# A change to a kernel

A Trainium2 kernel in raw Bass. Each change is traced through the code before it is run; then its result is given, and at the end why.

## The inputs

From the reference program:

~~~python
D_MODEL = 2048
BATCH = 1
SEQ = 256
DEPTH = 1
MIX_WIDTH = D_MODEL
HEAD_DIM = 128
ATTN_WIDTH = MIX_WIDTH // 2
ATTN_HEADS = ATTN_WIDTH // HEAD_DIM
POOL_WIDTH = MIX_WIDTH - ATTN_WIDTH
POOL_WINDOWS = (2, 4, 8, 16)
POOL_GROUPS = len(POOL_WINDOWS)
POOL_GROUP_WIDTH = POOL_WIDTH // POOL_GROUPS
IN_WIDTH = 3 * ATTN_WIDTH + POOL_WIDTH
MOBA_BLOCK = 256
MOBA_TOPK = 3
Q_CHUNK = 64
REL_BUCKETS = 32
REL_MAX_DIST = 1024
D_FF = 256 * ((8 * D_MODEL // 3 + 255) // 256)
CONV_WIDTH = 3
EPS = 1e-6
NEG = -1e30
DEPTH_2 = 2
N_META = 16
GRID_W = 64
EPS_2 = 1e-5
N_EVEN = (DEPTH_2 + 1) // 2
N_ODD = DEPTH_2 // 2
SSD_HEAD_DIM = 64
SSD_WIDTH = D_MODEL
SSD_HEADS = SSD_WIDTH // SSD_HEAD_DIM
SSD_GROUPS = 8
SSD_STATE = 128
SSD_GN = SSD_GROUPS * SSD_STATE
SSD_CONV = 5
SSD_CONV_CH = SSD_WIDTH + 2 * SSD_GN
CHUNK = 128
CONV_WIDTH_2 = D_MODEL
CONV_KERNEL = 31
IN_E = sum(IN_E_SIZES)
OUT_E = SSD_WIDTH + CONV_WIDTH_2
NA_HEAD_DIM = 64
NA_WIDTH = D_MODEL
NA_KH = 8
NA_KW = 16
def setup_inputs(seed=0):
    out = dict(first_inputs(seed))
    for name, value in second_inputs(seed + 1).items():
        if name != "x":
            out[name + "_2"] = value
    return out
def setup_inputs(seed=0):
    import zlib
    import numpy as np
    out = dict(_drawn_inputs(seed))
    spreads = {}
    factors = {'attn_norm_g': 3.832,
     'q_norm_g': 8.0,
     'k_norm_g': 8.0,
     'ffn_norm_g': 3.633,
     'conv_b': 7.642,
     'e_norm_g_2': 3.909,
     'e_conv_b_2': 3.938,
     'e_ssd_norm_g_2': 6.029,
     'e_dw_b_2': 8.0,
     'e_ln_g_2': 8.0,
     'e_ln_b_2': 8.0,
     'o_norm_g_2': 8.0,
     'o_rpb_2': 8.0,
     'final_norm_g_2': 22.183,
     'e_D_2': 64.0}
    for name, (base, spread) in spreads.items():
        noise = np.random.default_rng([zlib.crc32(name.encode()), seed]).standard_normal(out[name].shape)
        drawn = base * np.exp(spread * noise) if base else spread * noise
        out[name] = __import__('jax').numpy.asarray(drawn.astype(out[name].dtype))
    for name, factor in factors.items():
        out[name] = (out[name] * factor).astype(out[name].dtype)
    return out
~~~

## The kernel

This version passes the check below. Parts that the changes do not touch are left out, as marked.

~~~python
from contextlib import ExitStack
import concourse.bass as bass
import numpy as np
from concourse import mybir
P = 128
D = 2048
KT = D // P
META = 16
SEQ = 256
TOK = META + SEQ
HEADS = 8
FF = 5632
FT = FF // P
RING = 4
CW = 8 * P
LEAD = 3
EPS1, EPS2 = 1e-6, 1e-5
NEG = -1e30
NPAIR = 16
TAPS = 31
# ... lines 21 to 27 stand in the diff
ALU = mybir.AluOpType
ACT = mybir.ActivationFunctionType
AX = mybir.AxisListType.X
ADD, SUB, MUL, MAX = ALU.add, ALU.subtract, ALU.mult, ALU.max
PHASES = {
    "pin": (4, 4, 2), "qkv": (4, 12, 6), "mix": (8, 4, 2), "up": (44, 4, 2), "down": (8, 12, 2),
    "dt": (1, 4, 1), "xbc": (1, 8, 4), "ssd": (3, 24, 12), "ssd6": (1, 12, 6), "ssd7": (1, 4, 2), "glu": (8, 12, 6), "outa": (4, 8, 4),
    "outb": (8, 4, 2), "na": (16, 8, 4), "naout": (8, 4, 2),
}
def first(phase, what):
    n = 0
    for name, shape in PHASES.items():
        if name == phase:
            return n
        n += shape[0] * shape[what]
    raise KeyError(phase)
VECS = {}
_at = 0
for _name, _n in (("g_attn", 16), ("g_q", 1), ("g_k", 1), ("rel", 8), ("pool_scale", 8),
                  ("g_ffn", 16), ("g_even", 16), ("g_odd", 16), ("g_final", 16),
                  ("g_ssd", 16), ("ffn_conv", FT * 8),
                  ("conv5", 32 * 6), ("conv31", 16 * 32), ("ln_g", 16), ("ln_b", 16), ("d_skip", 16),
                  ("dt_bias", 1), ("a_log", 1)):
    VECS[_name] = (_at, _n)
    _at += _n
# ... lines 53 to 69 left out
def program(nc, io):
    ctx = ExitStack()
    with ctx:
# ... lines 73 to 84 left out
        x = at("x", KT * TOK)
        xhl = at("xhl", 2 * KT * TOK, F32R)
        xh, xl = xhl[:, 0:KT * TOK], xhl[:, KT * TOK:2 * KT * TOK]
        LINES = 3 * 16
        th, tl = xhl[:, LINES:LINES + KT * SEQ], xhl[:, LINES + KT * SEQ:LINES + 2 * KT * SEQ]
# ... lines 90 to 97 left out
        rs = [at(f"rs{n}", TOK) for n in range(2)]
        sq = at("sq", 2 * TOK)
        acc = at("acc", TOK)
        nv = at("nv", TOK)
        nt = at("nt", TOK)
# ... lines 103 to 131 left out
        yah = at("yah", KT * TOK, F32R, Y)
        yal = at("yal", KT * TOK, F32R, Y + 17408)
        zb = at("zb", KT * TOK, F32, Y + 34816)
        uc = at("uc", KT * TOK, F32, Y + 52224)
        ybh = at("ybh", KT * TOK, F32R, Y + 52224)
        ybl = at("ybl", KT * TOK, F32R, Y + 34816)
# ... lines 138 to 156 left out
        za = [nv, nt]
# ... lines 158 to 167 left out
        ohl = at("ohl", LINES + 2 * KT * SEQ, F32R, Y)
        oh, ol = ohl[:, LINES:LINES + KT * SEQ], ohl[:, LINES + KT * SEQ:LINES + 2 * KT * SEQ]
        n0 = Y + 34816
        btr = at("btr", 2 * 192, F32, n0)
        btm = at("btm", 4 * NK, F32, n0 + 3072)
        qt = at("qt", SEQ, F32, n0 + 6144)
        kt_ = at("kt", 4 * 72, F32, n0 + 7168)
        nvt = at("nvt", 2 * NK, F32, n0 + 1536)
        nz = at("nz", SEQ, F32, n0 + 9344)
        nzs = at("nzs", SEQ, F32, n0 + 10368)
        nvr = at("nvr", 4 * P, F32, n0 + 11392)
        nsc = [at(f"nsc{n}", NK, F32, n0 + (13440, 14144, 36864, 37568)[n]) for n in range(4)]
        nps = [at(f"nps{n}", 2 * SEQ, F32, n0 + (15104, 38272)[n]) for n in range(2)]
        nst = at("nst", 12, F32, n0 + 18176)
        nez = at("nez", SEQ, F32, n0 + 18240)
        no = at("no", SEQ, F32, n0 + 19264)
        result = at("result", KT * SEQ, F32, n0 + 20480)
        brow = nc.dram_tensor("bias_row", (HEADS, 384), F32, kind="Internal").ap()
        brows = nc.dram_tensor("bias_rows", (P, HEADS * 384), F32, kind="Internal").ap()
        arows = nc.dram_tensor("decay_rows", (64, TOK), F32, kind="Internal").ap()
        nrows = nc.dram_tensor("rpb_rows", (2 * NPAIR, 7, 64 * P), F32, kind="Internal").ap()
        bank = [ctx.enter_context(nc.psum_tensor(f"bank{n}", [P, 512], F32)) for n in range(8)]
        tapped, peg, pez, psum_l = ([bank[3][:, 0:TOK], bank[4][:, 0:TOK]], bank[5][:, 0:TOK],
                                    bank[6][:, 0:TOK], bank[7][:, 0:TOK])
        pin_bank = [bank[n] for n in (0, 1, 7, 3, 4, 5, 0, 1)]
# ... lines 193 to 198 stand in the diff
                sems[name] = ctx.enter_context(nc.semaphore(name))
            return sems[name]
        for s_ in range(RING):
            sem(f"raw_in{s_}")
        def chunk(phase, i, j):
            return i * PHASES[phase][1] + (first(phase, 1) + j)
        def turn(phase, i, j):
            return i * (PHASES[phase][1] // RING) + (first(phase, 1) + j) // RING
        def tile(phase, i, k):
            return i * PHASES[phase][2] + (first(phase, 2) + k)
        def pbank(phase, k):
            return bank[(first(phase, 2) + k) % 2]
        def wait_chunk_done(eng, phase, i, j):
            eng.wait_ge(sem("chunk_done"), chunk(phase, i, j) + (1 + RING))
        def wait_lo(eng, phase, i, j):
            eng.wait_ge(sem("lo_done"), chunk(phase, i, j) + (1 + RING))
        class Chain:
            def __init__(self, eng, name):
                self.eng, self.sem, self.base = eng, sem(name), 0
                self.begin()
            def begin(self, i=0, per=0, start=0):
                self.i, self.per, self.start, self.k = i, per, start, 0
            def mark(self, ins):
                ins.then_inc(self.sem, 1)
                self.k += 1
# ... lines 224 to 228 left out
            def link(self, ins):
                self.mark(ins)
                self.wait()
            def end(self, n=1):
                assert self.per in (0, self.k), f"{self.k} steps, not {self.per}"
                self.base += n * self.k
                self.begin()
# ... lines 236 to 254 left out
        def _(sp):
            def load(phase, i, j, weights, tiles, k, off, width):
                s = j % RING
                sp.wait_ge(sem("lo_done"), chunk(phase, i, j) + 1)
# ... lines 259 to 261 left out
                sp.dma_start(raw[s][:, 0:width], src[:, off:off + width]).then_inc(sem(f"raw_in{s}"), 16)
            def stream(phase, weights, tiles, per_tile, width=CW, first_tile=0):
# ... lines 264 to 271 left out
                else:
                    with sp.Fori(0, n) as i:
# ... lines 274 to 277 left out
            def x_load(q):
                part = slice(XPARTS[q] * TOK, XPARTS[q + 1] * TOK)
                sp.dma_start(x[:, part], io["x_tok"][:, part]).then_inc(sem(f"x_in{q}"), 16)
            sp.dma_start(raw[0][:, 0:2 * P], io["w_p"][0][:, 0:2 * P]).then_inc(sem("raw_first"), 16)
            x_load(1)
            sp.dma_start(raw[0][:, 2 * P:CW], io["w_p"][0][:, 2 * P:CW]).then_inc(sem("raw_in0"), 16)
# ... lines 284 to 288 left out
            sp.dma_start(onehot[0:33, :], io["c_onehot"][0:33, :]).then_inc(sem("onehot_in"), 16)
            for n in range(4, 10):
                pin_load(n)
            sp.dma_start(ident[:, :], io["c_ident"]).then_inc(sem("consts_in"), 16)
            sp.dma_start(corr[:, :], io["c_corr"]).then_inc(sem("consts_in"), 16)
            for n in range(10, 16):
                pin_load(n)
            for n in range(4):
                for j in range(12):
                    load("qkv", n, j, io["w_qkv"], 6, j // 2, (j % 2) * CW, CW)
                if n == 0:
                    sp.dma_start(vec[:, NFIRST:NVEC], io["vecs"][:, NFIRST:NVEC]).then_inc(sem("vec_in2"), 16)
                if n == 1:
                    for m in range(2):
                        sp.dma_start(poolw[m][:, :], io["w_pool"][m]).then_inc(sem("poolw_in"), 16)
                if n == 2:
                    sp.dma_start(tri[:, :].bitcast(F32), io["c_tri"]).then_inc(sem("mask_in"), 16)
                    sp.dma_start(cmask[:, :], io["c_cmask"]).then_inc(sem("mask_in"), 16)
            for n, half in enumerate((1, 0)):
                for j in range(4):
                    load("mix", n, j, io["w_mix"], 0, j, half * CW, CW)
            with sp.Fori(2, 8) as i:
                for j in range(4):
                    load("mix", i, j, io["w_mix"], 2, j // 2, (j % 2) * CW, CW)
            def rpb_row(n):
                src = bass.AP(tensor=io["rpb"].tensor, offset=(4 + n) * P,
                              ap=[[15 * P, 2 * NPAIR], [0, 64], [1, P]])
                sp.dma_start(nrows[:, n].rearrange("h (q n) -> h q n", q=64),
# ... lines 317 to 326 left out
            stream("ssd", io["w_ssm"], 12, 2, first_tile=4)
            stream("ssd6", io["w_ssm"], 0, 2, first_tile=40)
            stream("ssd7", io["w_ssm"], 0, 2, first_tile=46)
            rpb_row(5)
            stream("glu", io["w_glu"], 6, 2)
            rpb_row(6)
            stream("outa", io["w_outa"], 4, 2)
            stream("outb", io["w_outb"], 2, 2)
            sp.wait_ge(sem("nrows_out"), 16 * 7)
            with sp.Fori(0, NPAIR) as i:
                for j in range(4):
                    load("na", i, j, io["w_na"], 4, j // 2, (j % 2) * CW, CW)
                sp.wait_ge(sem("chunk_done"), chunk("na", 0, 0) + RING)
                sp.wait_ge(sem("btr_free"), i * 2 + 2)
                for h in range(2):
                    for r in range(4):
                        rows = nrows[bass.ds(i * 2 + h, 1), 3 - r:7 - r, 55:55 + 32 * (P - 1)]
                        rows = rows.rearrange("a r (c n) -> c (a r) n", n=P - 1)[:, :, 0:48]
                        sp.dma_start(btr[32 * r:32 * r + 32, 192 * h:192 * h + 192].rearrange(
                            "c (r n) -> c r n", r=4), rows).then_inc(sem("btr_in"), 16)
                for j in range(4, 8):
                    load("na", i, j, io["w_na"], 4, j // 2, (j % 2) * CW, CW)
            for n, (tile_, half) in enumerate(((0, 0), (1, 0), (2, 0), (0, 1), (1, 1), (2, 1), (3, 0), (3, 1))):
                load("naout", n // 4, n % 4, io["w_naout"], 0, tile_, half * CW, CW)
# ... lines 351 to 358 stand in the diff
        @block.gpsimd
        def _(pool):
            pool.sem_inc(sem("btr_free"), 2)
            G = nc.gpsimd
            gch = Chain(pool, "pool_steps")
            def p3(t, lo_, hi_, a0, a1, shift=0):
                return t[:, :].rearrange("p (t n) -> p t n", n=TOK)[:, lo_ - shift:hi_ - shift, a0:a1]
            gch.mark(G.memset(p3(praw, 0, 8, 0, META), 0.0))
            pool.wait_ge(sem("brow_ready"), 1)
            G.dma_start(brow[:, :], browt[0:HEADS, :]).then_inc(sem("brow_out"), 16)
            gch.mark(G.memset(p3(pa, 0, 8, 0, META), 0.0))
            pool.wait_ge(sem("brow_out"), 16)
            G.dma_start(brows[:, :], brow.rearrange("h n -> (h n)").unsqueeze(0).to_broadcast([P, HEADS * 384])
                        ).then_inc(sem("brows_out"), 16)
            gch.mark(G.memset(p3(pb, 2, 8, 0, META, 2), 0.0))
            pool.wait_ge(sem("brows_out"), 16)
            bt = btab[:, :].rearrange("p (h n) -> p h n", h=HEADS)
            G.dma_start(bt[:, :, 0:P], bass.AP(tensor=brows.tensor, offset=255, ap=[
                [HEADS * 384 - 1, P], [384, HEADS], [1, P]])).then_inc(sem("btab_in"), 16)
            G.dma_start(bt[:, :, P:384], bass.AP(tensor=brows.tensor, offset=127, ap=[
                [HEADS * 384 - 1, P], [384, HEADS], [1, SEQ]])).then_inc(sem("btab_in"), 16)
            def window(out, src, lo_, shift, so, ss):
                gch.link(G.tensor_tensor(p3(out, lo_, 8, META, TOK, so), p3(src, lo_, 8, META, TOK, ss),
                                         p3(src, lo_, 8, META - shift, TOK - shift, ss), ADD))
            def mixed(g, src, shift):
                w_ = 2 << g
                edge = p3(src, 2 * g, 2 * g + 2, META, 2 * META, shift)
                gch.link(G.tensor_tensor(
                    edge, edge, corr[:, META * g:META * g + META].unsqueeze(1).to_broadcast([P, 2, META]), MUL))
                mean_, p_ = p3(src, 2 * g, 2 * g + 2, META, TOK, shift), p3(praw, 2 * g, 2 * g + 2, META, TOK)
                gch.link(G.tensor_scalar(mean_, mean_, 1.0 / w_, None, MUL))
                G.tensor_tensor(p_, mean_, p_, SUB).then_inc(sem("mixed_ready"), 1)
# ... lines 391 to 402 left out
            def decay_rows(g, v):
                k, d = divmod(v, 2)
                row = arows[32 * d + 4 * g + 2 * k:32 * d + 4 * g + 2 * k + 2, :]
                row = row.rearrange("h n -> (h n)").unsqueeze(0).to_broadcast([P, 2 * TOK])
                G.dma_start(bc[v][:, :], row).then_inc(sem(f"bc_in{v}"), 16)
            def clamp(g, k):
# ... lines 409 to 411 left out
                for h in range(2):
                    for n, (rows, o, w_) in enumerate(SEGS):
                        c, t0 = n * 64 + 4 * g + 2 * k + h, h * TOK + FROM[0][n]
                        ins = G.tensor_scalar(ef[k][0:rows, h * DW + o:h * DW + o + w_], bc[2 * k][0:rows, t0:t0 + w_],
# ... lines 416 to 418 left out
            for n in range(4):
                G.memset(pad5[n][:, 0:2], 0.0)
                ins = G.memset(pad5[n][:, TOK + 2:TOK + 4], 0.0)
            ins.then_inc(sem("edges_ready"), 1)
            for n in range(2):
                for h in range(2):
                    G.memset(ef[n][:, h * DW + 416:h * DW + 432], 0.0)
                    G.memset(eb[n][:, h * DW + 416:h * DW + 432], 0.0)
                ins = G.memset(xr[n][:, 2 * SEQ:3 * SEQ], 0.0)
            ins.then_inc(sem("borders_ready"), 1)
            pool.wait_ge(sem("acs_ready"), 1)
            G.dma_start(arows[:, :], acs[0:64, :]).then_inc(sem("acs_out"), 16)
# ... lines 431 to 449 left out
            with pool.Fori(0, 8) as i:
                for j in range(12):
                    split("glu", i, j)
            with pool.Fori(0, 4) as i:
                for j in range(8):
                    split("outa", i, j)
            with pool.Fori(0, 8) as i:
                for j in range(4):
                    split("outb", i, j)
            pool.wait_ge(sem("mask_in"), 32)
            pool.wait_ge(sem("btr_in"), 128)
            def by_row(t_, o, from_, n):
                return t_[:, o:o + NK].rearrange("p (r n) -> p r n", r=4)[:, :, from_:from_ + n]
            for h in range(2):
                for b_ in range(2):
                    ins = G.memset(by_row(btm, (2 * h + b_) * NK, (0, NC)[b_], 4), 0.0)
            ins.then_inc(sem("meta_ready"), 1)
            pool.wait_ge(sem("meta_ready"), 1)
            with pool.Fori(0, NPAIR) as i:
                pool.wait_ge(sem("btr_in"), i * 128 + 128)
                pool.wait_ge(sem("btm_free"), i + 1)
                for h in range(2):
                    raw_ = btr[:, 192 * h:192 * h + 192].rearrange("p (r n) -> p r n", r=4)
                    for b_ in range(2):
                        m_ = cmask[:, 4 * NC * b_:4 * NC * (b_ + 1)].rearrange("p (r n) -> p r n", r=4)
# ... lines 475 to 480 stand in the diff
                nc.scalar.add_instruction(mybir.InstLoadActFuncSet(
                    name=nc.get_next_instruction_name(), act_func_set_id=n,
                    engine=mybir.EngineType.Activation, ins=[], outs=[]))
            act.dma_start(vec[:, 0:NFIRST], io["vecs"][:, 0:NFIRST]).then_inc(sem("vec_in"), 16)
            act.dma_start(x[:, 0:XPARTS[1] * TOK], io["x_tok"][:, 0:XPARTS[1] * TOK]).then_inc(sem("x_in0"), 16)
            EXP_LN, SILU, EXP_TANH, SIGMOID = 6, 18, 0, 2
            table(EXP_LN)
            A = nc.scalar
            ch = Chain(act, "act_steps")
            def split(phase, i, j, lead=LEAD):
                s = (j + lead) % RING
                act.wait_ge(sem(f"raw_in{s}"), turn(phase, i, j + lead) * 16 + 16)
                act.wait_ge(sem("chunk_done"), chunk(phase, i, j) + (lead + 1))
                A.copy(whi[s][:, :], raw[s][:, :]).then_inc(sem("hi_done"), 1)
            def evacuated(phase, i, k):
                act.wait_ge(sem("bank_free"), tile(phase, i, k) + 3)
            def gained(i, k):
                A.activation(tok(result, k, i, 2, 0, SEQ, SEQ), tok(x, k, i, 2, META, SEQ), ACT.Identity,
                             scale=vcol("g_final", k, i, 2)).then_inc(sem("gained"), 1)
            def square(src, k, n):
                act.wait_ge(sem("acc_done"), n + 1)
                A.activation(sq[:, k * TOK:k * TOK + TOK], src, ACT.Square).then_inc(sem("sq_done"), 1)
            def norm(n, from_=0):
                e = 0 if n < 2 else 1
                act.wait_ge(sem("ones_ready"), 1)
                act.wait_ge(sem("ss_done"), n + 1)
                A.activation(nt[:, from_:TOK], bank[2][:, from_:TOK], ACT.Ln, scale=1.0 / D,
                             bias=eps[:, e:e + 1]).then_inc(sem("ln_done"), 1)
                act.wait_ge(sem("ln_done"), n + 1)
                A.activation(nt[:, from_:TOK], nt[:, from_:TOK], ACT.Exp, scale=-0.5).then_inc(sem("r0_ready"), 1)
            def gate(out, src, func, ready, scale=1.0):
                A.activation(out, src, func, scale=scale).then_inc(sem(ready), 1)
            def residual(phase, ph):
                def body(i, last=False, begun=False):
                    for j in range(PHASES[phase][1]):
# ... lines 516 to 518 left out
                        if j % half == half - 1:
# ... lines 520 to 522 left out
                            if phase == "naout":
                                gained(i, k)
# ... lines 525 to 538 left out
            def first_hi(j):
                act.wait_ge(sem(f"raw_in{j}"), 16)
                A.copy(whi[j][:, :], raw[j][:, :]).then_inc(sem("hi_done"), 1)
            def scaled_hi(q):
                act.wait_ge(sem(f"x_in{q}"), 16)
                for n in range(XPARTS[q], XPARTS[q + 1]):
                    A.activation(th[:, n * SEQ:n * SEQ + SEQ], x[:, n * TOK + META:n * TOK + TOK], ACT.Identity,
                                 scale=vcol("g_attn", n)).then_inc(sem("xh_ready"), 1)
            def squares(q):
                m = 4 * (q % 2) * TOK
                A.activation(xsq[q // 2][:, m:m + 4 * TOK], x[:, 4 * q * TOK:4 * (q + 1) * TOK],
                             ACT.Square).then_inc(sem("sq_done"), 4)
            act.wait_ge(sem("raw_first"), 16)
            A.copy(whi[0][:, 0:2 * P], raw[0][:, 0:2 * P]).then_inc(sem("hi_first"), 1)
# ... lines 553 to 555 left out
            A.copy(whi[0][:, 2 * P:CW], raw[0][:, 2 * P:CW]).then_inc(sem("hi_done"), 1)
# ... lines 557 to 570 left out
            norm(0)
            split("pin", 1, 1)
            ch.end()
            def probs(h):
                act.wait_ge(sem("sc_ready"), h)
                A.activation(sc[:, 0:P], sc[:, 0:P], ACT.Exp, bias=sm[:, 0:1],
                             accum_out=sm[:, 2:3])
                A.activation(sc[:, P:384], sc[:, P:384], ACT.Exp, bias=sm[:, 1:2],
                             accum_out=sm[:, 3:4]).then_inc(sem("exp_done"), 1)
            def probs_out(h):
                act.wait_ge(sem("pt_done"), h)
                A.copy(pts[:, :], bank[5][:, 0:384]).then_inc(sem("pts_ready"), 1)
            def rsqrt(h):
                act.wait_ge(sem("vq_ready"), h)
                ch.link(A.activation(nq[:, :], vq[:, :], ACT.Ln))
                A.activation(nq[:, :], nq[:, :], ACT.Exp, scale=-0.5).then_inc(sem("r0q"), 1)
            def pool_hi(g):
                act.wait_ge(sem("pool_mm"), g + 1)
                for half in range(2):
                    n = 2 * g + half
                    ins = A.activation(fh[:, (8 + n) * SEQ:(9 + n) * SEQ],
# ... lines 592 to 594 left out
            def qkv(i, before=True, pooled=False):
                for j in range(12):
# ... lines 597 to 601 left out
                    if jj == 4:
                        evacuated("qkv", i, 3 * m + 1)
                        A.activation(sqq[:, :], qk[:, :], ACT.Square).then_inc(sem("sqq_ready"), 1)
# ... lines 605 to 638 left out
            norm(1)
            ch.end()
            table(SILU)
            def up(i, last=False):
                def tap(k):
                    u, c = ((ug, cg), (uv, cv))[k]
                    evacuated("up", i, k)
                    A.activation(c[:, :], u[:, 0:SEQ], ACT.Identity,
# ... lines 647 to 653 left out
                gate(nt[:, 0:SEQ], cg[:, :], ACT.Silu, "eg_up")
# ... lines 655 to 666 left out
            norm(2)
# ... lines 668 to 672 left out
            A.activation(ea[0:64, 0:1], vcol("a_log", rows=64), ACT.Exp)
            A.activation(dtb[0:64, :], dta[0:64, :], ACT.Exp, scale=-1.0).then_inc(sem("dt_exp"), 1)
            def cast(S, j):
                split(S.phase, S.i, S.j + j)
            def tap_x(S, q):
                evacuated(S.phase, S.i, S.k + 2 + q)
                A.activation(c5[q][:, :], pad5[q][:, 0:TOK], ACT.Identity, bias=vslot("conv5", S, 24, 24 + 6 * q + 5),
# ... lines 680 to 683 left out
            def relu(S, k):
# ... lines 685 to 687 left out
                for h in range(2):
                    for n, (rows, o, w_) in enumerate(SEGS):
                        t0 = h * TOK + FROM[1][n]
                        ins = A.activation(eb[k][0:rows, h * DW + o:h * DW + o + w_], bc[2 * k + 1][0:rows, t0:t0 + w_],
# ... lines 692 to 694 left out
            def exps(S, v):
# ... lines 696 to 698 left out
                A.activation(e_[:, :, 0:416], e_[:, :, 0:416], ACT.Exp, scale=(1.0, -1.0)[d])
                A.activation(e_[0:16, :, 416:DW], e_[0:16, :, 416:DW], ACT.Exp,
# ... lines 701 to 777 left out
            for n, S in enumerate(slots(0)):
# ... lines 779 to 805 left out
            norm(3)
            ch.end()
            def deviation(n):
                act.wait_ge(sem("ln_diff"), n + 1)
                act.wait_ge(sem("ln_acc"), n + 1)
                A.activation(lsq[:, n % 2 * TOK:n % 2 * TOK + TOK], uc[:, n * TOK:n * TOK + TOK],
                             ACT.Square).then_inc(sem("ln_sq"), 1)
            def swish(n):
                act.wait_ge(sem("lt_ready"), n + 1)
                A.activation(le[n % 2], lt[n % 2][:, :], ACT.Silu, bias=vcol("ln_b", n),
# ... lines 816 to 819 left out
            for c in range(4, 32):
# ... lines 821 to 823 left out
                if c == 12:
                    norm(4)
# ... lines 826 to 832 left out
            norm(5)
            ch.end()
            def nprobs(i, m):
                act.wait_ge(sem("nsc_ready"), i * 4 + (m - 3))
                A.activation(nsc[m][:, :], nsc[m][:, :], ACT.Exp, bias=nst[:, m:m + 1],
                             accum_out=nst[:, 4 + m:5 + m]).then_inc(sem("nexp_done"), 1)
            def nprobs_out(i, h):
                act.wait_ge(sem("npt_done"), i * 2 + (h - 1))
                A.copy(nps[h][0:NR, :], bank[3 + 2 * h][0:NR, :]).then_inc(sem("nps_ready"), 1)
            def nvalues_in(i):
                act.wait_ge(sem("nvt_done"), i)
                A.copy(nvr[0:NR, :], bank[2][0:NR, :]).then_inc(sem("nvr_ready"), 1)
# ... lines 845 to 853 left out
                    if j == 4:
                        evacuated("na", i, 1)
                        gate(nez[:, :], nz[:, :], ACT.Tanh, "nez_ready", 0.5)
                    if attn and j == 5:
                        nprobs_out(i, 0)
                        nprobs_out(i, 1)
            table(EXP_TANH)
            na(0, False)
            with act.Fori(1, NPAIR) as i:
                na(i, True)
            split("naout", 0, 0)
            nvalues_in(NPAIR)
            split("naout", 0, 1)
            for m in range(4):
                nprobs(NPAIR, m)
            table(EXP_LN)
            split("naout", 0, 2)
            nprobs_out(NPAIR, 0)
            nprobs_out(NPAIR, 1)
            split("naout", 0, 3)
            for n in range(4):
                split("naout", 1, n)
                evacuated("naout", n // 2, n % 2)
                square(tok(x, n % 2, n // 2, 2, 0, TOK), n % 2, 16 * 5 + n)
                gained(n // 2, n % 2)
            residual("naout", 5)
            norm(6, META)
        @block.tensor
        def _(pe):
            T = nc.tensor
            pe.sem_inc(sem("chunk_done"), RING)
            def by_lines(ap):
                if ap.shape[-1] != TOK:
                    return ap
                return bass.AP(tensor=ap.tensor, offset=ap.offset, ap=[ap.ap[0], [4, 4], [16, TOK // 16], [1, 4]])
            def product(phase, i, j, k, mh, ml, kts, width, off, n, start, stop, to=None, done=True):
                if start and phase not in ("pin", "mix", "outa", "naout"):
                    pe.wait_ge(sem("bank_free"), tile(phase, i, k) + 1)
                wait_lo(pe, phase, i, j)
                s, pb_ = j % RING, to if to else pbank(phase, k)
                out = pb_[:, 0:n]
                for n_, kt in enumerate(kts):
                    r, o = kt % (4 if phase == "dt" else 8), kt * width + off
                    wh, wl = whi[s][:, r * P:r * P + P], wlo[s][:, r * P:r * P + P]
                    head, last = start and n_ == 0, stop and n_ == len(kts) - 1
                    to_, xh_, xl_ = (by_lines(a) for a in (out, mh[:, o:o + n], ml[:, o:o + n]))
                    T.matmul(to_, wh, xh_, start=head, stop=False)
                    T.matmul(to_, wh, xl_, start=False, stop=False)
                    ins = T.matmul(to_, wl, xh_, start=False, stop=last)
                if done:
                    ins.then_inc(sem("chunk_done"), 1)
            def ktiles(j, per=2, total=16, size=8):
                return range(j % per * size, min(total, (j % per + 1) * size))
            def stream_x(phase, i, j, off=0, n=TOK):
# ... lines 908 to 910 left out
            def norm(n, cols=TOK):
                T.matmul(bank[2][:, 0:cols], ones[:, :], acc[:, 0:cols], start=True,
                         stop=True).then_inc(sem("ss_done"), 1)
# ... lines 914 to 941 left out
            norm(0)
# ... lines 943 to 972 left out
            def pooling(g):
# ... lines 974 to 976 left out
                for half in range(2):
                    for kc in range(2):
                        o = (g % 2 * 2 + kc) * SEQ + half * P
                        m = (2 * g + kc) * TOK + META
# ... lines 981 to 1007 left out
            def mixing(n, part, kts, out=None, start=False, stop=False, done=True):
                product("mix", part, n, n % 2, fh, fl, kts, SEQ, 0, SEQ, start, stop, out, done)
# ... lines 1010 to 1043 left out
            norm(1)
# ... lines 1045 to 1065 left out
            for j in range(4):
                pe.wait_ge(sem("xs_ready"), 32 + 4 * (j + 1))
                if j == 3:
                    pe.wait_ge(sem("acc_done"), 2 + 48)
                    norm(2)
# ... lines 1071 to 1075 left out
            for d in range(2):
                for n, from_ in enumerate(BLOCKS[d]):
# ... lines 1078 to 1083 left out
            def similarity(S):
                pe.wait_ge(sem("cx_ready"), S.at(4, 2))
                b_, c_ = cx[S.add % 2][0], cx[S.add % 2][1]
                for d in range(2):
                    for n, (rows, o, w_) in enumerate(SEGS):
# ... lines 1089 to 1105 left out
            def outputs(S, v):
# ... lines 1107 to 1111 left out
                for n, (_, o, w_) in enumerate(SEGS):
# ... lines 1113 to 1152 left out
            for n, S in enumerate(slots(0)):
# ... lines 1154 to 1165 left out
            norm(3)
# ... lines 1167 to 1226 left out
            def na(i, attn, more=True):
                for j in range(8):
                    k = j // 2
                    off, n = ((0, TOK), (META, SEQ), (META, SEQ), (0, TOK))[k]
                    if not attn and j < 2:
                        pe.wait_ge(sem("xs_ready"), 48 + 8 * (j + 1))
                    if not attn and j == 2:
                        pe.wait_ge(sem("acc_done"), 2 + 80)
                        norm(5)
# ... lines 1236 to 1277 left out
            def last_products(i, last=False):
                for j in range(4):
                    if j % 2 == 0:
                        pe.wait_ge(sem("bank_free"), tile("naout", i, j // 2) + 1)
                    if last and j == 3:
                        pe.wait_ge(sem("acc_done"), 2 + 95)
                        T.matmul(bank[2][:, META:TOK], ones[:, :], acc[:, META:TOK], start=True, stop=False)
# ... lines 1285 to 1293 left out
            T.matmul(bank[2][:, META:TOK], ones[:, :], sq[:, TOK + META:2 * TOK], start=False,
                     stop=True).then_inc(sem("ss_done"), 1)
        @block.vector
        def _(dve):
# ... lines 1298 to 1312 left out
            def scaled(phase, i, j, k, out, r, n=TOK, roff=0):
# ... lines 1314 to 1316 left out
            def both(src, hi_, lo_, gain):
                ch.link(V.tensor_scalar(hi_, src, gain, None, MUL))
                return V.scalar_tensor_tensor(out=lo_, in0=src, scalar=gain, in1=hi_.bitcast(F32),
                                              op0=MUL, op1=SUB)
            def both_of(src, hi_, lo_):
                ch.link(V.tensor_scalar(hi_, src, 1.0, None, MUL))
                return V.tensor_tensor(lo_, src, hi_.bitcast(F32), SUB)
            def add_square(k, n):
                dve.wait_ge(sem("sq_done"), n + 1)
                dve.wait_ge(sem("acc_done"), n + 2)
                V.tensor_tensor(acc[:, :], acc[:, :], sq[:, k * TOK:k * TOK + TOK],
                                ADD).then_inc(sem("acc_done"), 1)
            def newton(out, var, r0, t):
                ch.link(V.tensor_tensor(t, r0, r0, MUL))
                ch.link(V.scalar_tensor_tensor(out=t, in0=t, scalar=-0.5, in1=var, op0=MUL, op1=MUL))
                ch.link(V.scalar_tensor_tensor(out=out, in0=t, scalar=1.5, in1=r0, op0=ADD, op1=MUL))
            def norm_begin(n, e, from_=0):
                dve.wait_ge(sem("ln_done"), n + 1)
                V.tensor_scalar(nv[:, from_:TOK], bank[2][:, from_:TOK], 1.0 / D, e, MUL,
                                ADD).then_inc(sem("nv_ready"), 1)
            def norm_end(n, out, from_=0):
                dve.wait_ge(sem("nv_ready"), n + 1)
                dve.wait_ge(sem("r0_ready"), n + 1)
                newton(out[:, from_:TOK], nv[:, from_:TOK], nt[:, from_:TOK], acc[:, from_:TOK])
            def norm(n, out, e, from_=0):
                norm_begin(n, e, from_)
                norm_end(n, out, from_)
            V.memset(eps[:, 0:1], EPS1)
            V.memset(eps[:, 1:2], EPS2)
# ... lines 1346 to 1350 left out
            def scaled_lo(q):
                dve.wait_ge(sem(f"x_in{q}"), 16)
                for n in range(XPARTS[q], XPARTS[q + 1]):
                    o = slice(n * SEQ, n * SEQ + SEQ)
                    dve.wait_ge(sem("xh_ready"), n + 1)
                    V.scalar_tensor_tensor(out=tl[:, o], in0=x[:, n * TOK + META:n * TOK + TOK],
                                           scalar=vcol("g_attn", n), in1=th[:, o].bitcast(F32), op0=MUL,
                                           op1=SUB).then_inc(sem("xs_ready"), 1)
            def pin(n):
                wait_chunk_done(dve, "pin", *((1, n) if n < 4 else (n // 2, n % 2 * 2 + 1)))
                freed("pin", n // 2, n % 2, V.tensor_tensor(
                    praw[:, n * TOK + META:n * TOK + TOK], pin_bank[n][:, 0:SEQ], rs[0][:, META:TOK], MUL))
# ... lines 1363 to 1379 left out
            ch.mark(V.tensor_tensor(a_[:, 0:4 * TOK], a_[:, 0:4 * TOK], a_[:, 4 * TOK:8 * TOK], ADD))
            split("pin", 0, 2)
            dve.wait_ge(sem("sq_done"), 16)
            ch.mark(V.tensor_tensor(b_[:, 0:4 * TOK], b_[:, 0:4 * TOK], b_[:, 4 * TOK:8 * TOK], ADD))
            split("pin", 0, 3)
            ch.wait()
            ch.link(V.tensor_tensor(a_[:, 0:4 * TOK], a_[:, 0:4 * TOK], b_[:, 0:4 * TOK], ADD))
            ch.link(V.tensor_tensor(a_[:, 0:2 * TOK], a_[:, 0:2 * TOK], a_[:, 2 * TOK:4 * TOK], ADD))
            V.tensor_tensor(acc[:, :], a_[:, 0:TOK], a_[:, TOK:2 * TOK], ADD).then_inc(sem("acc_done"), 16)
            split("pin", 1, 0)
            norm_begin(0, EPS1)
            dve.wait_ge(sem("brow_done"), 1)
            V.tensor_copy(browt[0:HEADS, :], bank[6][0:HEADS, 0:384]).then_inc(sem("brow_ready"), 1)
            norm_end(0, rs[0])
# ... lines 1394 to 1413 left out
            def softmax_in(h):
# ... lines 1415 to 1419 left out
                ch.link(V.scalar_tensor_tensor(out=sc[:, :], in0=bank[3][:, 0:384],
                                               scalar=float(P) ** -0.5, in1=bias, op0=MUL, op1=ADD))
# ... lines 1422 to 1434 left out
            r0 = rs[0]
# ... lines 1436 to 1446 left out
            def variance(h):
                dve.wait_ge(sem("ssq_done"), h)
                V.tensor_scalar(vq[:, :], bank[2][:, :], 1.0 / P, EPS1, MUL,
                                ADD).then_inc(sem("vq_ready"), 1)
# ... lines 1451 to 1459 left out
            def qkv(i, before=(True, True), pooled=False):
                for m in range(2):
# ... lines 1462 to 1472 left out
                    scaled("qkv", i, 6 * m + 1, 3 * m, qk[:, 0:SEQ], r0, SEQ, META)
# ... lines 1474 to 1481 left out
                    scaled("qkv", i, 6 * m + 3, 3 * m + 1, qk[:, SEQ:512], r0, SEQ, META)
# ... lines 1483 to 1487 left out
                    scaled("qkv", i, 6 * m + 5, 3 * m + 2, vt[:, :], r0, SEQ, META)
# ... lines 1489 to 1509 left out
            def residual(phase, ph, off, n, gain=None):
                ch.link(V.memset(acc[:, :], 0.0))
# ... lines 1512 to 1515 left out
                def landed(i, j, k, from_, ready):
                    wait_chunk_done(dve, phase, ready, j)
                    xt = tok(x, k, i, 2, off, n)
                    freed(phase, i, k, V.tensor_tensor(xt, from_[:, 0:n], xt, ADD))
# ... lines 1520 to 1574 left out
            residual("mix", 1, META, SEQ, "g_ffn")
# ... lines 1576 to 1578 left out
            norm(1, rs[1], EPS1)
            ch.end()
            def taps(u, c, k, i):
                dve.wait_ge(sem("tap_done"), i * 2 + (k + 1))
                ch.link(V.scalar_tensor_tensor(out=c[:, :], in0=u[:, 1:SEQ + 1],
                                               scalar=vcol("ffn_conv", 4 * k + 1, i, 8),
                                               in1=c[:, :], op0=MUL, op1=ADD))
                return V.scalar_tensor_tensor(out=c[:, :], in0=u[:, 2:SEQ + 2],
                                              scalar=vcol("ffn_conv", 4 * k + 2, i, 8),
                                              in1=c[:, :], op0=MUL, op1=ADD)
            def up(i, last=False):
                split("up", i, 1)
                scaled("up", i, 1, 0, ug[:, 2:SEQ + 2], rs[1], SEQ, META)
# ... lines 1592 to 1594 left out
                scaled("up", i, 3, 1, uv[:, 2:SEQ + 2], rs[1], SEQ, META)
# ... lines 1596 to 1601 left out
                ch.link(V.tensor_tensor(cg[:, :], nt[:, 0:SEQ], cv[:, :], MUL))
# ... lines 1603 to 1612 left out
            residual("down", 2, META, SEQ, "g_even")
            split("dt", 0, 0)
            split("dt", 0, 1)
            norm_begin(2, EPS2)
            split("dt", 0, 2)
            norm_end(2, rs[0])
            ch.link(V.memset(acc[:, :], 0.0))
# ... lines 1620 to 1622 left out
            freed("dt", 0, 0, V.tensor_tensor(dtx[H, :], pbank("dt", 0)[H, 0:TOK], rs[0][H, :], MUL))
            ch.link(V.tensor_scalar(dtx[H, :], dtx[H, :], vcol("dt_bias", rows=64), None, ADD))
# ... lines 1625 to 1628 left out
            def series(first, last):
                for n in range(first, last - 1, -1):
                    ch.link(V.scalar_tensor_tensor(out=dtc[H, :], in0=dtc[H, :], scalar=2.0 / (2 * n + 1),
                                                   in1=dtb[H, :], op0=ADD, op1=MUL))
            def dt_ratio():
                dve.wait_ge(sem("dt_exp"), 1)
                ch.link(V.tensor_scalar(dtc[H, :], dtb[H, :], 2.0, None, ADD))
# ... lines 1636 to 1641 left out
            def dt_softplus():
                ch.link(V.scalar_tensor_tensor(out=dtc[H, :], in0=dtc[H, :], scalar=2.0, in1=dta[H, :],
                                               op0=ADD, op1=MUL))
                ch.link(V.scalar_tensor_tensor(out=dtx[H, :], in0=dtx[H, :], scalar=0.0, in1=dtc[H, :],
                                               op0=MAX, op1=ADD))
                ch.link(V.tensor_scalar(dta[H, :], dtx[H, :], ea[H, 0:1], -1.0, MUL, MUL))
            def dt_sums():
                ch.link(V.tensor_tensor_scan(acs[H, :], dta[H, :], dta[H, :], 0.0, ADD, ALU.bypass))
# ... lines 1650 to 1653 left out
            def evac_x(S, q):
                scaled(S.phase, S.i, S.j + 5 + 2 * q, S.k + 2 + q, pad5[q][:, 2:TOK + 2], rs[0])
            def taps_x(S, q):
                dve.wait_ge(sem("c5_begun"), S.at(4, 4 + q + 1))
                for n in range(1, 5):
                    ins = V.scalar_tensor_tensor(out=c5[q][:, :], in0=pad5[q][:, n:n + TOK],
                                                 scalar=vslot("conv5", S, 24, 24 + 6 * q + n), in1=c5[q][:, :],
                                                 op0=MUL, op1=ADD)
# ... lines 1662 to 1671 left out
            def turned(S):
                dve.wait_ge(sem("xt_done"), S.at(1, 1))
                dve.wait_ge(sem("y_done"), S.at(4, 2))
                for d in range(2):
# ... lines 1676 to 1681 left out
                    V.tensor_tensor(
                        xr[d][0:16, 2 * SEQ:3 * SEQ].rearrange("p (h c) -> p h c", h=4),
                        bank[6][0:16, d * SEQ:d * SEQ + SEQ].rearrange("p (h c) -> p h c", h=4),
                        dt_[0:16, 2, :].unsqueeze(2).to_broadcast([16, 4, 64]), MUL)
                    V.tensor_tensor(
                        xr[d][:, 0:2 * SEQ].rearrange("p (n h c) -> p n h c", n=2, h=4),
                        bank[4 + d][:, :].rearrange("p (n h c) -> p n h c", n=2, h=4),
                        dt_[:, 0:2, :].unsqueeze(3).to_broadcast([P, 2, 4, 64]),
                        MUL).then_inc(sem("xr_ready"), 1)
            def weights(S, v):
# ... lines 1692 to 1696 left out
                for rows, o, w_ in ((P, 0, 416), (16, 416, 16)):
                    s_ = cbm[d][0:rows, o:o + w_].unsqueeze(1).to_broadcast([rows, 2, w_])
                    ins = V.tensor_tensor(e_[0:rows, :, o:o + w_], e_[0:rows, :, o:o + w_], s_, MUL)
                ins.then_inc(sem("m_ready"), 1)
            def evac_z(S, k):
                scaled(S.phase, S.i, S.j + 2 * k + 1, S.k + k, za[k][:, :], rs[0])
            def gated(S, k):
                dve.wait_ge(sem("ez_ready"), S.at(2, k + 1))
                dve.wait_ge(sem("y_done"), S.at(4, 2 * k + 4))
                ch.link(V.scalar_tensor_tensor(out=za[k][:, :], in0=cx[S.add % 2][2 + k][:, :],
                                               scalar=vslot("d_skip", S, 2, k),
                                               in1=bank[2 + k][:, 0:TOK], op0=MUL, op1=ADD))
# ... lines 1709 to 1800 left out
            for n, S in enumerate(slots(0)):
# ... lines 1802 to 1815 left out
            with dve.Fori(0, 8) as i:
                ch.begin(i, 2 * (1 + TAPS + 1 + 1 + 1))
                for m in range(2):
                    scaled("glu", i, 6 * m + 1, 3 * m, gt[:, :], rs[0])
                    scaled("glu", i, 6 * m + 3, 3 * m + 1, vt2[:, :], rs[0])
# ... lines 1821 to 1823 left out
                    def tap(n):
# ... lines 1825 to 1827 left out
                        if n == 0:
                            ins = V.tensor_scalar(out, src, c, vcol("conv31", 32 * m + TAPS, i, 64),
                                                  MUL, ADD)
                        elif n == 1:
                            ins = V.tensor_scalar(out, src, c, None, MUL)
                        else:
                            ch.wait(back=1)
                            ins = V.scalar_tensor_tensor(out=out, in0=src, scalar=c, in1=acc_, op0=MUL,
                                                         op1=ADD)
# ... lines 1837 to 1839 left out
                    scaled("glu", i, 6 * m + 5, 3 * m + 2, zt[:, :], rs[0])
# ... lines 1841 to 1843 left out
                    ch.link(V.tensor_tensor(uct, tapped[0], c31[:, :], ADD))
                    ch.link(V.tensor_tensor(psum_l, psum_l, uct, ADD))
# ... lines 1846 to 1853 left out
            def summed(n):
                dve.wait_ge(sem("ln_sq"), n + 1)
                dve.wait_ge(sem("ln_acc"), n + 2)
                V.tensor_tensor(squares, squares, lsq[:, n % 2 * TOK:n % 2 * TOK + TOK],
                                ADD).then_inc(sem("ln_acc"), 1)
            def added(n):
# ... lines 1860 to 1863 left out
                V.tensor_tensor(xt, xt, out, ADD).then_inc(sem("bank_free"), 1)
# ... lines 1865 to 1875 left out
            norm(3, ars, EPS2)
# ... lines 1877 to 1892 left out
            norm(4, lrs, EPS2)
# ... lines 1894 to 1904 left out
            norm(5, rs[1], EPS2)
            rv, rq = nv, nt
            ch.mark(V.tensor_scalar(rv[:, :], rs[1][:, :], 0.5, None, MUL))
            ch.link(V.tensor_scalar(rq[:, :], rs[1][:, :], 0.125, None, MUL))
            ch.end()
            def nsoft_in(i, m):
# ... lines 1911 to 1915 left out
                ins = V.tensor_tensor(nsc[m][:, :], bank[3 + m][:, 0:NK], btm[:, o:o + NK], ADD)
# ... lines 1917 to 1938 left out
            def pair_gate(i):
                dve.wait_ge(sem("nez_ready"), i)
                ch.link(V.scalar_tensor_tensor(out=nzs[:, :], in0=nez[:, :], scalar=1.0, in1=nz[:, :],
                                               op0=ADD, op1=MUL))
            r1 = rs[1]
            def view(ap, dims):
                return bass.AP(tensor=ap.tensor, offset=ap.offset, ap=[ap.ap[0]] + dims)
            def keyed(i, j, k, to, r_):
# ... lines 1947 to 1953 left out
                V.tensor_tensor(view(to[:, 0:META], meta), view(from_[:, 0:META], twice), view(r_[:, 0:META], twice), MUL)
                freed("na", i, k, V.tensor_tensor(view(to[:, 4:TOK], rows), view(from_[:, META:TOK], dims),
                                                  view(r_[:, META:TOK], dims), MUL))
            def na(i, attn, more=True):
# ... lines 1958 to 1975 left out
                scaled("na", i, 3, 1, nz[:, :], r1, SEQ, META)
                split("na", i, 4)
                split("na", i, 5)
                wait_chunk_done(dve, "na", i, 5)
                freed("na", i, 2, V.tensor_tensor(by_blocks(qt[:, :]), by_rows(pbank("na", 2)[:, 0:SEQ]),
                                                  by_rows(rq[:, META:TOK]), MUL))
                split("na", i, 6)
                split("na", i, 7)
                keyed(i, 7, 3, kt_, r1)
            na(0, False)
            na(1, True, False)
            ch.end()
            with dve.Fori(2, NPAIR) as i:
                ch.begin(i, 10, 2)
                na(i, True)
            ch.end(NPAIR - 2)
            split("naout", 0, 0)
            for m in range(4):
                nsoft_in(NPAIR, m)
            split("naout", 0, 1)
            for m in range(4):
                nsoft_out(NPAIR, m)
            pair_out(NPAIR, 1)
            pair_gate(NPAIR)
            split("naout", 0, 2)
            split("naout", 0, 3)
# ... lines 2002 to 2014 stand in the diff
    if order is not None:
        t = t[order]
    return np.ascontiguousarray(t).reshape(-1, P, k)
def _cols(a):
    if a.ndim == 1:
        return a.reshape(-1, P).T
    return a.reshape(a.shape[0], -1, P).transpose(2, 1, 0)
def _rows(a):
    out = np.zeros((P, a.shape[1]), a.dtype)
    out[:a.shape[0]] = a
    return out
def _layout(i):
    f = np.float32
    w_in, e_in, o_in = i["w_in"][0], i["e_w_in_2"][0], i["o_w_in_2"][0]
    w_up, n = i["w_up"][0], np.arange
    x_all = np.concatenate([i["meta_tokens_2"], i["x"][0]], axis=0)
    conv = np.concatenate([i["conv_w"][0], i["conv_b"]], axis=0)
    conv = _cols(conv).reshape(P, 2, FT, 4).transpose(0, 2, 1, 3)
    c5 = _cols(np.concatenate([i["e_conv_w_2"][0], i["e_conv_b_2"]], axis=0))
    by_group = np.stack([16 + n(8), 24 + n(8), 2 * n(8), 2 * n(8) + 1], axis=1)
    c5 = c5.reshape(P, 32, 6)[:, by_group.reshape(-1)]
    c31 = _cols(np.concatenate([i["e_dw_w_2"][0], i["e_dw_b_2"]], axis=0))
    rel = _rows(np.concatenate([i["rel_bias"].T, np.ones((1, HEADS), f)], axis=0))
    parts = {
        "g_attn": _cols(i["attn_norm_g"][0]), "g_ffn": _cols(i["ffn_norm_g"][0]),
# ... lines 2040 to 2068 left out
    r, t_ = n(P)[:, None], n(TOK)[None, :]
    tri = np.concatenate([(t_[:, f:f + w_] - s_ - r) * q >= 0
# ... lines 2071 to 2076 left out
    t = n(META)
# ... lines 2078 to 2080 left out
    return {
        "x_tok": np.ascontiguousarray(x_all.reshape(TOK, KT, P).transpose(2, 1, 0)).reshape(P, -1),
# ... lines 2083 to 2093 left out
def kernel(**inputs):
# ... lines 2095 to 2101 left out
    io["out"] = nc.dram_tensor("out", (P, KT * SEQ), F32, kind="ExternalOutput").ap()
    program(nc, io)
    r = run_bass_kernel_spmd(nc, [arrays], core_ids=[0])
    y = r.results[0]["out"].reshape(P, KT, SEQ)
    return np.ascontiguousarray(y.transpose(2, 1, 0)).reshape(1, SEQ, D)
~~~

## The check

Each version is built for the chip and then run in the instruction-level simulator with its race detector on. The run must end, and the outputs must be finite and agree with the reference within bounds. A version can fail by a data race, a semaphore race, a deadlock, NaN or inf, wrong values, a read of memory that it has not written, or a refusal by the build. The simulator fills memory that was never written with NaN and refuses most reads of bytes that still belong to an earlier tile.

## Change 1, to the kernel above

~~~diff
--- before.py
+++ after.py
@@ -21,7 +21,7 @@
 BK = (P, P, TOK - 2 * P)
 NK, NR, NC, NS = 176, 88, 40, 44
 XPARTS = (0, 2, 4, 8, 12, 16)
-STORES = ((0, 4), (4, 8), (8, 12), (12, 14), (14, 16))
+STORES = (("scaled", 0, 4), ("shared", 10, 13), ("scaled", 4, 8), ("shared", 13, 16), ("scaled", 8, 10))
 F32 = mybir.dt.float32
 F32R = mybir.dt.float32r
 BF16 = mybir.dt.bfloat16
@@ -193,6 +193,7 @@
         four = (bank[1], bank[0], bank[4], bank[5])
         mean, lrs, squares = bank[3][:, 0:TOK], bank[7][:, 0:TOK], bank[7][:, 0:TOK]
         le = [bank[6][:, 0:TOK], bank[3][:, 0:TOK]]
+        root = bank[4][:, 0:SEQ]
         sems = {}
         def sem(name):
             if name not in sems:
@@ -351,8 +352,8 @@
             with sp.Fori(2, 8) as i:
                 for j in range(4):
                     load("naout", i, j, io["w_naout"], 2, j // 2, (j % 2) * CW, CW)
-            for n, (lo_, hi_) in enumerate(STORES):
-                sp.wait_ge(sem("result_ready"), n + 1)
+            for n, (by, lo_, hi_) in enumerate(STORES):
+                sp.wait_ge(sem(f"result_{by}"), n // 2 + 1)
                 o = slice(lo_ * SEQ, hi_ * SEQ)
                 sp.dma_start(io["out"][:, o], result[:, o]).then_inc(sem("stored"), 16)
             sp.wait_ge(sem("stored"), 16 * len(STORES))
@@ -475,6 +476,13 @@
                         from_ = raw_[:, :, (8, 0)[b_]:(8, 0)[b_] + NC]
                         ins = G.tensor_tensor(by_row(btm, (2 * h + b_) * NK, (4, 0)[b_], NC), from_, m_, ADD)
                     ins.then_inc(sem("btr_free"), 1)
+            pool.wait_ge(sem("gained"), KT)
+            pool.wait_ge(sem("root_ready"), 1)
+            for by, lo_, hi_ in STORES:
+                if by == "shared":
+                    part = result[:, lo_ * SEQ:hi_ * SEQ].rearrange("p (t n) -> p t n", n=SEQ)
+                    G.tensor_tensor(part, part, rs[0][:, META:TOK].unsqueeze(1).to_broadcast([P, hi_ - lo_, SEQ]),
+                                    MUL).then_inc(sem("result_shared"), 1)
         @block.scalar
         def _(act):
             def table(n):
@@ -2002,13 +2010,22 @@
             pair_out(NPAIR)
             ch.end()
             residual("naout", 5, META, SEQ)
-            norm(6, rs[0], EPS2, META)
+            norm_begin(6, EPS2, META)
+            dve.wait_ge(sem("nv_ready"), 7)
+            dve.wait_ge(sem("r0_ready"), 7)
+            t_, r0_ = acc[:, META:TOK], nt[:, META:TOK]
+            ch.link(V.tensor_tensor(t_, r0_, r0_, MUL))
+            ch.link(V.scalar_tensor_tensor(out=t_, in0=t_, scalar=-0.5, in1=nv[:, META:TOK], op0=MUL, op1=MUL))
+            V.scalar_tensor_tensor(out=rs[0][:, META:TOK], in0=t_, scalar=1.5, in1=r0_, op0=ADD,
+                                   op1=MUL).then_inc(sem("root_ready"), 1)
+            ch.link(V.scalar_tensor_tensor(out=root, in0=t_, scalar=1.5, in1=r0_, op0=ADD, op1=MUL))
             ch.end()
             dve.wait_ge(sem("gained"), KT)
-            for lo_, hi_ in STORES:
-                part = result[:, lo_ * SEQ:hi_ * SEQ].rearrange("p (t n) -> p t n", n=SEQ)
-                V.tensor_tensor(part, part, rs[0][:, META:TOK].unsqueeze(1).to_broadcast([P, hi_ - lo_, SEQ]),
-                                MUL).then_inc(sem("result_ready"), 1)
+            for by, lo_, hi_ in STORES:
+                if by == "scaled":
+                    part = result[:, lo_ * SEQ:hi_ * SEQ].rearrange("p (t n) -> p t n", n=SEQ)
+                    V.tensor_tensor(part, part, root.unsqueeze(1).to_broadcast([P, hi_ - lo_, SEQ]),
+                                    MUL).then_inc(sem("result_scaled"), 1)
 def _tiles(w, order=None):
     k, n = w.shape
     t = w.reshape(k // P, P, n // P, P).transpose(2, 1, 0, 3)
~~~

### Trace

1. Hunks in order.
   - `STORES` changes from five ranges to five tagged ranges, `scaled` or `shared`.
   - `root = bank[4][:, 0:SEQ]` is a new PSUM name: bank 4, 1024 of its 2048 bytes per partition.
   - SP now waits on `result_scaled` or `result_shared` with `n // 2 + 1`, in place of `result_ready` with `n + 1`.
   - GpSimd gains waits on `gained` and `root_ready`, plus two in-place multiplies of `result` by `rs[0]`.
   - VectorE expands `norm(6, rs[0], EPS2, META)` inline. It writes the root to `rs[0]` with `root_ready`, then to `root`, and multiplies only the `scaled` ranges.

2. Do the ranges cover the result once? Scaled: 0-4, 4-8, 8-10. Shared: 10-13, 13-16. Together that is tiles 0 through 15, with no overlap. In elements, VectorE writes 0 to 2559 and GpSimd 2560 to 4095 of `result`, so the two engines never touch the same bytes.

3. Do the SP waits match the increments?
   - n=0: scaled, needs 1.
   - n=1: shared, needs 1.
   - n=2: scaled, needs 2.
   - n=3: shared, needs 2.
   - n=4: scaled, needs 3.

   VectorE increments `result_scaled` after 0-4, 4-8 and 8-10, giving 1, 2, 3. GpSimd increments `result_shared` after 10-13 and 13-16, giving 1, 2. Each semaphore has one incrementing engine, so no foreign increment can satisfy a wait early. The final wait is `16 * len(STORES)` = 80, and five DMAs give 80. It asks for the full total, so sharing `stored` among DMAs in flight is harmless.

4. The expanded norm. `norm_begin(6, EPS2, META)` waits for `ln_done` 7, reads bank 2, writes `nv[:, 16:272]` and increments `nv_ready` to 7 (calls 0 to 6). The explicit waits are `nv_ready` 7 and `r0_ready` 7, the same values as `norm_end` with n=6. The first two `newton` steps appear with `ch.link`, so `t_` is finished before it is read. The third step occurs twice: once into `rs[0]` carrying `root_ready`, once into `root` carrying the chain mark. Both have the form (t + 1.5) * r0, so both copies hold the same value. `ch` still takes three links, and `ch.end()` with `per` 0 asserts nothing.

5. Is the unlinked write of `rs[0]` a hazard on VectorE? The next instruction reads `t_` and `r0_` and writes bank 4. Neither output is the other's input, and both only read `acc` and `nt`. The multiplies afterwards read `root`, not `rs[0]`. The Trainium skill's VectorE page warns that the DRAIN does not make a same-engine read-after-write safe. Of these two outputs VectorE reads only `root`, and `ch.link` marks the write and waits for it. Closed.

6. Who else uses bank 4 at this point? Late users on printed lines are `nsoft_in`, which reads `bank[3 + m]` and so bank 4 at m=1, and the TensorE writes feeding it. `nprobs_out` reads banks 3 and 5, and `nvalues_in` reads bank 2. The naout products use banks 0 to 3, and the norm matmul uses bank 2. The last TensorE instruction is the second bank 2 matmul carrying `ss_done`. The Trainium skill states that matmuls complete in program order, so `ss_done` 7 implies every earlier TensorE write to bank 4 has landed. ScalarE's `Ln` waits for `ss_done` 7 and carries `ln_done`; its queue is strict FIFO, and its PSUM reads precede that. VectorE waits for `ln_done` 7 before `norm_begin`. Therefore nothing on another engine is inside bank 4 when `root` is written. VectorE's own earlier reads of it, in `nsoft_in`, lie many linked steps back.

7. Is anything in bank 4 needed afterwards? The attention for pair 16 finishes before the naout residual, and no printed instruction reads bank 4 after norm 6 other than the new multiplies. GpSimd does not touch `root`; it reads `rs[0]`, so the rule that GpSimd cannot access PSUM is respected. Both operands of its multiply and its output are SBUF.

8. Operands of the VectorE multiply: `part` in SBUF, `root` in PSUM broadcast over 4, 4 and 2 tiles with step 0, output SBUF. That is one PSUM tensor input, and the Trainium skill allows at most one. The `root` write is fp32, a 4-byte dtype, which VectorE may write to PSUM. The two SBUF/PSUM operands all start at partition 0, so the different-quadrant hang condition does not arise.

9. The GpSimd side. Its added lines stand at the level of the block, after `with pool.Fori(0, NPAIR)`, so they run once. `gained` reaches 16: four from the explicit naout loop and, on the printed pattern, the others from `residual("naout", 5)`; VectorE's unchanged wait asks for the same `KT`. All are ScalarE increments on completion, and 16 is the full total, so every `result` tile has been written. `root_ready` 1 comes from the `rs[0]` write itself, so columns 16 to 271 are present; the read takes exactly `META:TOK`. No later instruction writes `rs[0]`.

10. Could GpSimd cores read each other's partitions? Each multiply is elementwise, and its input is produced by ScalarE and VectorE behind semaphores. The two multiplies cover distinct tiles, so neither reads the other's output. Closed without a wait between them.

11. Deadlock? GpSimd now waits at its tail for VectorE and ScalarE. Neither needs anything GpSimd would issue after its 16 pair trips: its last work was `btr_free`. SP waits on both result semaphores in a fixed order, but the producers do not wait for SP. No cycle exists.

12. Memory and names. `result` spans n0+20480 to n0+36864, ending where `nsc[2]` begins, so the split adds no overlap. No SBUF is allocated. `result_ready` goes and three semaphores arrive, net two; the full count cannot be formed from the printed lines, and nothing printed suggests it is close to the limit. GpSimd competing for the shared port only blocks, without changing data.

13. Weighing. No step leaves a fault open. The riskiest new access is the VectorE write of `root` into bank 4, formerly an attention score bank; `dve.wait_ge(sem("ln_done"), n + 1)` with n=6, behind `ss_done` 7, closes it. The `rs[0]` read on GpSimd is closed by `pool.wait_ge(sem("root_ready"), 1)`. The version is expected to pass.

Verdict before the run: it passes the check (chance of passing: 91 in 100).

### Result

The version passed the check.

## Why change 1 passed

A near version failed with a data race:

~~~text
PsumBankConflict: PSUM bank conflict (core 0): DVE READ(bank4) and the earlier Activation READ(bank4) both use PSUM bank 4, partitions 0-31, and nothing orders them: the earlier instruction is Activation instruction #1544 and engine DVE is only synchronized with Activation instructions through #1543.
Prior Instruction I-4186 : ACT TensorCopy wait:S[root_ready]>=1 out=[dt.float32@rs0_68_set+16:[[272, 128], [1, 256]]] in=[dt.float32@bank4_set:[[512, 128], [1, 256]]]  update:S[root_copied]++1
[cut]
~~~

From that version to this one:

~~~diff
--- before.py
+++ after.py
@@ -22,5 +22,5 @@
 NK, NR, NC, NS = 176, 88, 40, 44
 XPARTS = (0, 2, 4, 8, 12, 16)
-STORES = (("scaled", 0, 5), ("shared", 12, 14), ("scaled", 5, 9), ("shared", 14, 16), ("scaled", 9, 12))
+STORES = (("scaled", 0, 4), ("shared", 10, 13), ("scaled", 4, 8), ("shared", 13, 16), ("scaled", 8, 10))
 F32 = mybir.dt.float32
 F32R = mybir.dt.float32r
@@ -478,5 +478,5 @@
                     ins.then_inc(sem("btr_free"), 1)
             pool.wait_ge(sem("gained"), KT)
-            pool.wait_ge(sem("root_copied"), 1)
+            pool.wait_ge(sem("root_ready"), 1)
             for by, lo_, hi_ in STORES:
                 if by == "shared":
@@ -887,6 +887,4 @@
             residual("naout", 5)
             norm(6, META)
-            act.wait_ge(sem("root_ready"), 1)
-            A.copy(rs[0][:, META:TOK], root).then_inc(sem("root_copied"), 1)
         @block.tensor
         def _(pe):
@@ -2019,8 +2017,8 @@
             ch.link(V.tensor_tensor(t_, r0_, r0_, MUL))
             ch.link(V.scalar_tensor_tensor(out=t_, in0=t_, scalar=-0.5, in1=nv[:, META:TOK], op0=MUL, op1=MUL))
-            V.scalar_tensor_tensor(out=root, in0=t_, scalar=1.5, in1=r0_, op0=ADD,
+            V.scalar_tensor_tensor(out=rs[0][:, META:TOK], in0=t_, scalar=1.5, in1=r0_, op0=ADD,
                                    op1=MUL).then_inc(sem("root_ready"), 1)
-            ch.end()
-            dve.wait_ge(sem("root_ready"), 1)
+            ch.link(V.scalar_tensor_tensor(out=root, in0=t_, scalar=1.5, in1=r0_, op0=ADD, op1=MUL))
+            ch.end()
             dve.wait_ge(sem("gained"), KT)
             for by, lo_, hi_ in STORES:
~~~

The risky spot is bank 4, which now holds `root` while two engines need the same value. VectorE writes the root twice. The first write goes to SBUF as `rs[0][:, META:TOK]` with `.then_inc(sem("root_ready"), 1)`, and GpSimd multiplies from it after `pool.wait_ge(sem("root_ready"), 1)`. The second goes to `root`, inside `ch.link(...)`, and only VectorE reads it. No other engine opens bank 4 after that, so the bank needs no cross-engine order.

The near version had the single write go to `root`, and ScalarE made the SBUF copy with `A.copy(rs[0][:, META:TOK], root)`. Between the write and its reads of `root`, VectorE waited for `root_ready`, its own increment, and for `gained`, whose increments ScalarE issues before the copy; it never waited for the copy itself. The message names the pair: a DVE read of bank 4 and the earlier Activation read I-4186, with DVE synchronized with Activation only through #1543, one short of #1544. `root_copied` was waited on by GpSimd alone.

The deciding rule is in the message, and the Trainium skill's PSUM page agrees: two engines on one bank and quadrant collide, reads against reads included. Dropping the copy and writing `rs[0]` from VectorE removes the second reader.

The older users of bank 4 are kept off by `ss_done` 7 and then `ln_done` 7, both before `root` is written. Part of the attention and naout code there is left out.

The trace in hindsight. The forecast was right. Steps 6 and 7 decided it: no other engine is inside bank 4 when `root` is written or read. Steps 4 and 9 add that `rs[0]` carries its own `root_ready`, so GpSimd never needs PSUM. 

Recounted: `result_scaled` reaches 3, `result_shared` 2, `stored` 80, and `result` ends at n0+36864.

Step 6 rested on left-out lines: the body of `pair_out`, the tail of the TensorE attention, and part of `last_products`. Step 9 took the twelve later `gained` increments from a partly printed `residual`. The pass settles both for the simulator. A run on the chip is not run.

To carry over. When a value is placed in a PSUM bank for one engine and another engine needs it too, check every pair of accesses to that bank, two reads included. A wait on the producer's semaphore does not order two consumers.
